# A change to a kernel

A Trainium2 kernel in raw Bass. Each change is traced through the code before it is run; then its result is given, and at the end why.

## The inputs

From the reference program:

~~~python
D_MODEL = 1024
BATCH = 1
SEQ = 512
DEPTH = 1
CHUNK = 64
N_META = 16
Q_BLOCK = 128
EPS = 1e-6
ROPE_THETA = 10000.0
CONV_W = 256
CONV_K = 3
MLA_HEADS = 8
QK_NOPE = 64
QK_ROPE = 32
QK_HEAD = QK_NOPE + QK_ROPE
V_HEAD = 64
MLA_W = MLA_HEADS * V_HEAD
Q_RANK = 256
KV_RANK = 128
RET_HEADS = 4
RET_HEAD = 64
RET_W = RET_HEADS * RET_HEAD
D_MIX = CONV_W + MLA_W + RET_W
IN_SPLITS = (CONV_W, CONV_W, CONV_W, CONV_W, Q_RANK, KV_RANK, QK_ROPE, MLA_W, RET_W, RET_W, RET_W, RET_W)
D_IN = int(np.sum(IN_SPLITS))
IN_OFFSETS = tuple(int(o) for o in np.cumsum(IN_SPLITS)[:-1])
MIX_WIDTH = D_MODEL
ATTN_WIDTH = MIX_WIDTH // 2
CONV_WIDTH = MIX_WIDTH - ATTN_WIDTH
HEAD_DIM = 64
N_HEADS = ATTN_WIDTH // HEAD_DIM
DILATED_PATTERNS = ((128, 1), (512, 4), (2048, 16))
CONV_KERNEL = 31
N_EXPERTS = 16
CAPACITY_FACTOR = 2
D_FF_EXPERT = 2816
NEG_INF = -1e30
IN_COLS = 3 * ATTN_WIDTH + 2 * CONV_WIDTH
_drawn_inputs = setup_inputs
def setup_inputs(seed=0):
    out = dict(first_inputs(seed))
    for name, value in second_inputs(seed + 1).items():
        if name != "x":
            out[name + "_2"] = value
    return out
def setup_inputs(seed=0):
    import zlib
    import numpy as np
    out = dict(_drawn_inputs(seed))
    spreads = {}
    factors = {'conv_b': 5.803,
     'q_a_norm': 8.0,
     'kv_a_norm': 6.714,
     'q_norm': 8.0,
     'k_norm': 8.0,
     'ret_norm': 3.117,
     'norm1_g_2': 4.703,
     'q_norm_g_2': 8.0,
     'k_norm_g_2': 8.0,
     'conv_dw_b_2': 5.858,
     'conv_ln_g_2': 13.539,
     'conv_ln_b_2': 8.0,
     'norm2_g_2': 4.129}
    for name, (base, spread) in spreads.items():
        noise = np.random.default_rng([zlib.crc32(name.encode()), seed]).standard_normal(out[name].shape)
        drawn = base * np.exp(spread * noise) if base else spread * noise
        out[name] = __import__('jax').numpy.asarray(drawn.astype(out[name].dtype))
    for name, factor in factors.items():
        out[name] = (out[name] * factor).astype(out[name].dtype)
    return out
~~~

## The kernel

This version passes the check below. Parts that the changes do not touch are left out, as marked.

~~~python
from contextlib import ExitStack
import numpy as np
import concourse.bass as bass
from concourse import mybir
F32 = mybir.dt.float32
U32 = mybir.dt.uint32
ALU = mybir.AluOpType
ACT = mybir.ActivationFunctionType
AX = mybir.AxisListType
P = 128
D = 1024
KD = D // P
S = 512
NT = S // P
META = 16
LT = S + META
# ... lines 17 to 19 left out
QH, NOPE, ROPE, VH, MH = 96, 64, 32, 64, 8
RH, RD = 4, 64
C_CX, C_CB, C_CC, C_CZ, C_Q, C_KR, C_RQ, C_RV = 0, 256, 512, 768, 1024, 1408, 1952, 2464
H2, HD = 8, 64
TAPS, PAD = 31, 15
SH, CG_W = 4, 32
# ... lines 26 to 41 left out
TOTAL = 53200 + (16384 - SCRATCH) // 4
# ... lines 43 to 58 left out
    at = 0
# ... lines 60 to 70 left out
    at = 0
# ... lines 72 to 85 left out
        self.arena, self.at, self.end = arena, at, end
# ... lines 87 to 91 left out
class Own:
    def __init__(self, eng, sem):
        self.eng, self.sem, self.n = eng, sem, 0
    def __call__(self, ins):
        ins.then_inc(self.sem, 1)
# ... lines 97 to 100 left out
def build(nc, x, meta, wd, w_uq, w_ukv, w_router, w1, w3, w2, prm, ident_d, tab_d, iota_d, mask_d, out):
    with ExitStack() as ctx:
        A = ctx.enter_context(nc.sbuf_tensor("arena", [P, TOTAL], F32))
        PS = ctx.enter_context(nc.psum_tensor("PS", [P, 8, 512], F32))
        PF = PS[:, :, :].rearrange("p b c -> p (b c)")
        def sem(name):
            return ctx.enter_context(nc.semaphore(name))
        X = A[:, XOFF:XOFF + NT * D].rearrange("p (t d) -> p t d", t=NT)
        sm = Carve(A, SMALL, TOTAL)
# ... lines 110 to 139 left out
        c1 = Carve(A, 0, WS)
        UT = c1(KD * LT).rearrange("p (k c) -> p k c", k=KD)
        YT = A[:, 0:KD * S].rearrange("p (k c) -> p k c", k=KD)
# ... lines 143 to 159 left out
        UPW = A[:, PRE_AT:PRE_AT + 2 * 768 + 1024]
# ... lines 161 to 167 left out
        KT = c1(MH * LT).rearrange("p (h c) -> p h c", h=MH)
# ... lines 169 to 172 left out
        SD = [A[:, QK0:QK0 + 1792], BUFA[:, 0:1792], A[:, c1.at - 2048:c1.at - 256], A[:, BUFA_AT + 1792:BUFA_AT + 3584]]
        SCZ = A[:, QK0 + 1792:QK0 + 2816]
        RSQ = [BUFA[:, 0:512], BUFA[:, 512:1024]]
        RVAR = [BUFA[:, 1024:1536], BUFA[:, 1536:2048]]
        RFAC = [A[:, QK0:QK0 + 512], A[:, QK0 + 512:QK0 + 1024]]
        RTMP = A[:, QK0 + 1024:QK0 + 1536]
        PB = [BUFA[:, LT * i:LT * (i + 1)] for i in range(4)] + [A[:, QK0 + LT * i:QK0 + LT * (i + 1)] for i in range(2)]
        PT = [a.rearrange("p (f c) -> p f c", f=2) for a in (A[:, QK0 + 2 * LT:QK0 + 2 * LT + 1024], SCR)]
        PM0 = QK0 + 2 * LT + 1024
        PM = [A[:, PM0 + P * i:PM0 + P * (i + 1)] for i in range(2)]
        PTM = A[:, PM0 + 256:PM0 + 384]
        VM = A[:, PM0 + 384:PM0 + 896]
        KRG = c1(160).rearrange("p (t c) -> p t c", t=5)
        REP = c1(P)
        c2 = Carve(A, KD * LT, YT2_AT)
        U2f = c2(2048)
        U2 = [U2f[:, 0:D], U2f[:, D:2 * D]]
        UT2 = c2(KD * S).rearrange("p (k c) -> p k c", k=KD)
        CU2 = c2(4 * CW).rearrange("p (b c) -> p b c", b=4)
        CA = c2(4 * S).rearrange("p (b c) -> p b c", b=4)
        SCB = [c2(512), c2(512)]
        LV, LY, LA = c2(512), c2(512), c2(512)
        XN, XT1, XT2, XSQ = c2(512), c2(512), c2(512), c2(512)
        V2 = c2(NT * 512)
        QT2, KT2 = (c2(4 * S).rearrange("p (j c) -> p j c", j=4) for _ in range(2))
        SM = [A[:, 512 * i:512 * (i + 1)] for i in range(6)]
# ... lines 199 to 204 stand in the diff
        RG += [c2(RW) for _ in range(2)]
        DWD = [PT2.rearrange("p f c -> p (f c)"), c2(1024), U2f[:, 0:1024], U2f[:, 1024:2048]]
        LSQ = U2f.rearrange("p (b c) -> p b c", b=4)
        RING = [A[:, i * 2 * FF:(i + 1) * 2 * FF] for i in range(PAIRS)]
        PRE_IN = [A[:, WS:WS + FF], A[:, PRE_AT:PRE_AT + FF]]
        W2R = A[:, W2_AT:W2_AT + 2 * RH2].rearrange("p (h j c) -> p h j c", h=2, j=FJ)
        H2N = A[:, WS + WSLOT:WS + WSLOT + NT * D].rearrange("p (t d) -> p t d", t=NT)
        ca = Carve(A, WS, WS + WSLOT)
        S1, HH = ca(FH), ca(FH)
        HHJ = HH.rearrange("p (c j) -> p j c", j=FJ)
        HT = ca(FJ * P).rearrange("p (j c) -> p j c", j=FJ)
        cb = Carve(A, TB, TOTAL)
        SEL = cb(NT * CAP).rearrange("p (t c) -> p t c", t=NT)
        cb_g = cb.at
        G = cb(S)
        XE = cb(KD * CAP).rearrange("p (k c) -> p k c", k=KD)
        JUNK = A[:, cb_g:cb_g + D]
        YE = cb(512)
        XT = cb(512)
        H2TF = cb(D)
        H2T = H2TF.rearrange("p (k c) -> p k c", k=KD)
        AB = cb(S).rearrange("p (t c) -> p t c", t=NT)
        TRI = cb(P)
        CNT = cb(4 * NT).rearrange("p (t c) -> p t c", t=NT)
# ... lines 229 to 234 left out
        WSL = [A[:, WS + i * WSLOT:WS + (i + 1) * WSLOT] for i in range(2)]
# ... lines 236 to 240 left out
        dwd_ready tap_done conv_psum f2_psum b_exp b_one b_sig cu_done z_psum z_sq z_ms z_rs z_free zr_ready zT_psum zT_evac v_evac s2_psum nm2_ready
        p2_done pt2_psum pt2_evA pv2_psum ps2_ready yt2_evac cv_done ln_sum mean_psum cen_done lsq_done
        var_psum lv_ready lrs_done ly_ready y2_done op2_psum xo2_done h2n_ready h2T_psum h2T_ready lg_psum
        lg_sub lg_exp aff_ready ab_ready abT_psum cnt_done rank_done gates_ready sel_ready aux_ready gx_psum idg_psum idg_ready xt_ready xT_psum xe_ready s1_done hh_done
        ring_used ht_psum ht_evD ht_evA ye_ready sc_psum sc_add sc_copy out_done act_own dve_own gp_own""".split()
        s = {n: sem(n) for n in names}
        x_in = [sem(f"x_in{i}") for i in range(5)]
        ws_in = [sem(f"ws_in{i}") for i in range(2)]
        rg_in = [sem(f"rg_in{b}") for b in range(4)]
        ring_in = [sem(f"ring_in{i}") for i in range(PAIRS)]
        tail_in = [sem(f"tail_in{i}") for i in range(2)]
        pre_in = [sem(f"pre_in{i}") for i in range(2)]
        half_in = x_in[0:4]
        def place(m, first):
            return m if first and m < PRE else m - 1
        def landed(i, v, first):
            return v * 16 if i % PAIRS == PAIRS - 1 or first and i < PAIRS else v * 16 + 16
        ws_level, level = [], [0, 0]
        for g, (_, parts) in enumerate(GROUPS):
            level[g % 2] += 16 * len(parts)
            ws_level.append(level[g % 2])
        released = {0: ("lat_psum", 3), 1: ("sil_psum", 2), 2: ("e_psum", 5), 3: ("sil_psum", 6), 4: ("f_psum", 4),
                    5: ("f_psum", 8), 6: ("op_psum", 7), 7: ("op_psum", 8), 8: ("f2_psum", 4), 9: ("f2_psum", 8),
                    10: ("z_psum", 4), 11: ("z_psum", 8), 12: ("z_psum", 12)}
        def group(g):
            n = sum(c for _, c in GROUPS[g][1])
            return WSL[g % 2][:, 0:KD * n].rearrange("p (k c) -> p k c", k=KD)
        def score_banks(i):
            t = TURNS[i // MH]
# ... lines 270 to 275 stand in the diff
        def toks(t):
            return (t * P, P) if t < NT else (S, META)
        def ucol(t):
            return META + t * P if t < NT else 0
        UTX = UT[:, :, META:LT]
        LAT0 = META + 256
        block = ctx.enter_context(nc.Block())
        @block.sync
        def _(sp):
            def load_group(g):
                if g >= 2:
                    name, v = released[g - 2]
                    sp.wait_ge(s[name], v)
                at = 0
                for c, n in GROUPS[g][1]:
                    sp.dma_start(group(g)[:, :, at:at + n],
                                 wd[GROUPS[g][0]].rearrange("(k p) c -> p k c", p=P)[:, :, c:c + n]).then_inc(ws_in[g % 2], 16)
                    at += n
            sp.dma_start(X[:, 0, :], x[0:P, :]).then_inc(x_in[0], 16)
            sp.dma_start(ident, ident_d).then_inc(s["cst_in"], 16)
            for t in range(1, NT):
                sp.dma_start(X[:, t, :], x[t * P:(t + 1) * P, :]).then_inc(x_in[t], 16)
                if t == 1:
                    sp.dma_start(prm_s[:, 0:PRM_FIRST], prm[:, 0:PRM_FIRST]).then_inc(s["prm_in"], 16)
                    load_group(0)
# ... lines 301 to 325 left out
            sp.wait_ge(s["yt2_evac"], 4)
# ... lines 327 to 374 left out
        def _(gp):
# ... lines 376 to 399 left out
            gp.tensor_tensor(SQ[:, 0:512], SQ[:, 0:512], SQ[:, 512:1024], ALU.add).then_inc(s["gp_ready"], 1)
# ... lines 401 to 407 left out
            own(gp.tensor_scalar(tq_a, tq_a, HD ** -0.5, None, ALU.mult))
            own(gp.tensor_scalar(tq_b, tq_b, HD ** -0.5, None, ALU.mult))
# ... lines 410 to 419 left out
            def add_blocks(src, ready):
                for j in range(1, 4):
                    gp.wait_ge(s[ready], j + 1)
                    i = gp.tensor_tensor(LA, src[:, 0, :] if j == 1 else LA, src[:, j, :], ALU.add)
# ... lines 424 to 431 left out
        def _(act):
# ... lines 433 to 455 left out
            def rv_out(t):
                _, n = toks(t)
                act.wait_ge(s["rv_psum"], t + 1)
                act.activation(KR[0:n, t, :], PS[0:n, t % 2, 0:32], ACT.Copy)
                act.activation(RV[0:n, t * 256:(t + 1) * 256], PS[0:n, t % 2, 32:288], ACT.Copy).then_inc(s["rv_evac"], 1)
# ... lines 461 to 470 left out
            act.activation(MV, PS[:, 2, 0:288], ACT.Copy).then_inc(s["part_copy"], 1)
            rv_out(3), rv_out(4)
            act.wait_ge(s["lat_rstd"], 1)
            def evac(t):
# ... lines 475 to 480 left out
                if t < NT:
                    q = PS[:, 3:5, 0:384]
                    act.activation(QTOK[t % 2].rearrange("p (b c) -> p b c", b=2), q, ACT.Copy, scale=rstd[:, t:t + 1])
# ... lines 484 to 486 left out
                act.activation(KTOK[t % 2][0:n, :].rearrange("p (h c) -> p h c", h=MH)[:, :, 0:NOPE], kv[:, :, 0:NOPE], ACT.Copy, scale=r)
                act.activation(QSQ[0:n, 768:1280].rearrange("p (h c) -> p h c", h=MH), kv[:, :, 0:NOPE], ACT.Square, scale=r)
                act.activation(V1[0:n, t * 512:(t + 1) * 512].rearrange("p (h c) -> p h c", h=MH), kv[:, :, NOPE:128], ACT.Copy,
# ... lines 490 to 497 left out
            def qT_out(t):
                act.wait_ge(s["qT_psum"], t + 1)
                for f in range(2):
                    i = act.activation(QT[0:QH, 4 * f:4 * f + 4, t * P:(t + 1) * P],
                                       PS[0:QH, f, :].rearrange("p (h c) -> p h c", h=4), ACT.Copy, scale=prm_c("qn")[0:QH, :])
                i.then_inc(s["qT_evac"], 1)
            def rrT_out(t):
# ... lines 505 to 507 left out
                if t < NT:
                    act.activation(RQT[:, :, c:c + n], ps[:, 0:2, :], ACT.Copy)
                act.activation(RKT[:, :, c:c + n], ps[:, 2:4, 0:n], ACT.Copy).then_inc(s["rrT_evac"], 1)
# ... lines 511 to 535 left out
            act.activation(MR, PS[:, 4, 0:256], ACT.Copy).then_inc(s["part_copy"], 1)
            sil_exp(4), sil_sig(4), rrT_out(3), sil_exp(5), rrT_out(4), sil_sig(5)
            def conv_copy(b):
                act.wait_ge(s["f_psum"], 5 + 2 * b)
                act.activation(CU1[:, b, :].rearrange("p (h c) -> p h c", h=2), PS[:, 2:4, 0:LH], ACT.Copy).then_inc(s["cc_evac"], 1)
# ... lines 541 to 560 left out
            def pt_out(n):
# ... lines 562 to 565 left out
                act.activation(PT[n % 2][:, :, 0:c], PS[:, 4:6, 0:c], ACT.Copy).then_inc(s["pt_evac"], 1)
# ... lines 567 to 588 left out
            def zT_out(i):
# ... lines 590 to 592 left out
                act.activation(dst[:, :, t * P:(t + 1) * P], PS[:, i % 2, :].rearrange("p (j c) -> p j c", j=4), ACT.Copy)\
                    .then_inc(s["zT_evac"], 1)
            for i in range(2 * NT):
# ... lines 596 to 600 left out
                rsqrt_seed(rs[i % 2][:, 0:8], ms[i % 2][:, 0:8], 1.0 / HD).then_inc(s["z_rs"], 1)
# ... lines 602 to 608 left out
                    act.wait_ge(s["lv_ready"], 1)
                    own(act.activation(LY, LV, ACT.Ln))
                    own.settle()
                    act.activation(LY, LY, ACT.Exp, scale=-0.5).then_inc(s["lrs_done"], 1)
            def ln_exp(j):
                act.wait_ge(s["ly_ready"], j + 1)
                if j >= 2:
                    act.wait_ge(s["y2_done"], j - 1)
                act.activation(SCB[j % 2], CA[:, j, :], ACT.Exp, scale=-1.0).then_inc(s["sil_exp"], 1)
            def ln_sig(j):
                act.wait_ge(s["sil_one"], 9 + j)
                own(act.activation(SCB[j % 2], SCB[j % 2], ACT.Ln))
                own.settle()
                act.activation(SCB[j % 2], SCB[j % 2], ACT.Exp, scale=-1.0).then_inc(s["sil_sig"], 1)
            def v_out(t):
                act.wait_ge(s["z_psum"], 2 * NT + 1 + t)
                act.activation(V2[:, t * 512:(t + 1) * 512], PS[:, 4 + t % 4, :], ACT.Copy).then_inc(s["v_evac"], 1)
            ln_exp(0), ln_exp(1), ln_sig(0), ln_sig(1)
            zT_out(2 * NT - 1)
            ln_exp(2), v_out(0), ln_exp(3), ln_sig(2), ln_sig(3)
            for t in range(1, NT - 1):
                v_out(t)
            def probs2(i):
                act.wait_ge(s["nm2_ready"], i + 1)
                act.activation(SM[i % 6], SM[i % 6], ACT.Exp, scale=-1.0, bias=nmax[:, i % 4:i % 4 + 1],
# ... lines 634 to 645 stand in the diff
                if n == 0:
# ... lines 647 to 653 stand in the diff
            def h2n_out(t):
                act.activation(H2N[:, t, :].rearrange("p (k q) -> p k q", k=KD), X[:, t, :].rearrange("p (q k) -> p k q", k=KD), ACT.Copy, scale=rstd[:, t:t + 1]).then_inc(s["h2n_ready"], 1)
            for t in range(NT):
                if t == NT - 1:
                    act.wait_ge(s["op2_psum"], 7)
                    h2n_out(0), h2n_out(1), h2n_out(2)
                act.wait_ge(s["xo2_done"], 2 * t + 2)
                own(act.activation(JUNK, X[:, t, :], ACT.Square, accum_out=stat[:, t:t + 1]))
                own.settle()
                rsqrt_seed(rstd[:, t:t + 1], stat[:, t:t + 1], 1.0 / D).then_inc(s["ustat"], 1)
                if t < NT - 1:
                    act.wait_ge(s["part_psum"], 3 + t)
                    act.activation(LGQ, PS[:, 7, P:2 * P], ACT.Copy).then_inc(s["part_copy"], 1)
                act.wait_ge(s["lg_sub"], t + 1)
                act.activation(AEX[:, t, :], PS[:, 7, t * E:(t + 1) * E], ACT.Exp, scale=rstd[:, t:t + 1], bias=NMX[:, t:t + 1],
                               accum_out=ESUM[:, t:t + 1]).then_inc(s["lg_exp"], 1)
            h2n_out(NT - 1)
            act.preload_act_table(ACT.Silu)
            def gather_copy(e, halves):
                w = 512 // halves
                for a in range(halves):
                    act.wait_ge(s["gx_psum"], 2 * e + (a + 1) * (3 - halves))
                    act.activation(XT[:, a * w:(a + 1) * w], PS[:, 7 - a, 0:w], ACT.Copy).then_inc(s["xt_ready"], 3 - halves)
            def expert(e, first, last_one):
                act.wait_ge(s["ring_used"], e * CHUNKS + KD)
# ... lines 679 to 684 left out
                act.activation(HT[:, 0:4, :], PF[:, 0:4 * P].rearrange("p (j c) -> p j c", j=4), ACT.Copy).then_inc(s["ht_evA"], 1)
                if last_one:
                    for n in LAST_ACT:
                        act.wait_ge(s["sc_psum"], e * (2 * NT) + n + 1)
                        act.activation(X[:, n // 2, n % 2 * 512:n % 2 * 512 + 512], PS[:, LAST_BANK[n], :], ACT.Copy).then_inc(s["sc_copy"], 1)
# ... lines 690 to 695 left out
        def _(dve):
            own = Own(dve, s["dve_own"])
            def refine(y, sums, inv_n, have_v=None, signal=None):
                n, w = y.shape
                v, a = var[0:n, 0:w], newt[0:n, 0:w]
                if have_v is None:
                    own(dve.tensor_scalar(v, sums, inv_n, EPS, ALU.mult, ALU.add))
# ... lines 703 to 706 left out
                i = dve.scalar_tensor_tensor(y, a, 1.5, y, ALU.add, ALU.mult)
# ... lines 708 to 751 left out
            own(dve.tensor_scalar(var[:, 0:4], PS[:, 7, 32:36], 1.0 / 256, EPS, ALU.mult, ALU.add))
            own(dve.tensor_scalar(var[:, 4:8], PS[:, 7, 36:40], 1.0 / 128, EPS, ALU.mult, ALU.add))
            own(dve.tensor_scalar(var[0:META, 8:9], PS[0:META, 7, 40:41], 1.0 / 128, EPS, ALU.mult, ALU.add))
# ... lines 755 to 759 left out
            own(dve.tensor_reduce(krs, KRQ, AX.X, ALU.add))
# ... lines 761 to 765 left out
            own(dve.tensor_tensor(KRG, KRQ, KRT, ALU.add))
            def reduce_heads(t):
# ... lines 768 to 772 left out
                own(dve.tensor_reduce(m[0:n, 8:16], QSQ[0:n, 768:1280].rearrange("p (h c) -> p h c", h=MH), AX.X, ALU.add))
                if t < NT:
                    own(dve.tensor_reduce(m[:, 0:8], QSQ[:, 0:768].rearrange("p (h c) -> p h c", h=MH), AX.X, ALU.add))
                own.settle()
                dve.tensor_scalar(m[0:n, 8:16], m[0:n, 8:16], krs[0:n, t:t + 1], None, ALU.add).then_inc(s["ms_ready"], 1)
            def apply_heads(t):
# ... lines 779 to 784 left out
                if t < NT:
# ... lines 786 to 798 left out
                    dve.tensor_tensor(q[:, :, 64:96], t1, t2, ALU.add).then_inc(s["q_ready"], 1)
# ... lines 800 to 810 left out
            def rotate(t):
# ... lines 812 to 827 left out
                dve.tensor_tensor(t1, t1, t2, ALU.add).then_inc(s["rr_ready"], 1)
            def silu_one(i, e):
                dve.wait_ge(s["sil_exp"], i + 1)
                dve.tensor_scalar(e, e, 1.0e18, 1.0, ALU.min, ALU.add).then_inc(s["sil_one"], 1)
# ... lines 832 to 846 left out
            def ret_decay(i):
                h, b = 2 * (i // 10) + i % 2, i // 2 % 5
                dve.wait_ge(s["rs_psum"], i + 1)
                if b < NT:
                    n = S - b * P
                    o = [0, 512, 896, 1152][b]
                    ins = dve.tensor_tensor(SD[h][:, o:o + n], PS[:, i % 2, 0:n], dec[:, h, 0:n], ALU.mult)
                else:
                    ins = dve.tensor_tensor(SD[h][0:META, 1280:1792], PS[0:META, i % 2, :], dec[0:META, h, META:LT], ALU.mult)
                ins.then_inc(s["ret_s"], 1)
# ... lines 857 to 867 left out
            def ret_var(j):
                dve.wait_ge(s["ro_ms"], j + 1)
                dve.tensor_scalar(RVAR[j], PS[:, j, :], EPS, None, ALU.add).then_inc(s["ro_v"], 1)
            def ret_norm(j):
# ... lines 872 to 877 left out
                own(dve.scalar_tensor_tensor(RFAC[j], RTMP, 1.5, RFAC[j], ALU.add, ALU.mult))
# ... lines 879 to 896 left out
            def conv_ops():
# ... lines 898 to 901 left out
                for j in range(3):
                    for b in range(2):
                        w = prm_c("cw", b * 3 + j)
                        if j == 0:
                            own(dve.tensor_scalar(acc[b], CU1[:, b, 0:S], w, prm_c("cb", b), ALU.mult, ALU.add))
                        else:
                            own.settle(conv_last[b])
                            own(dve.scalar_tensor_tensor(acc[b], CU1[:, b, j:j + S], w, acc[b], ALU.mult, ALU.add))
# ... lines 910 to 964 left out
            def residual(q):
                t, n = TURNS[q // 2], q % 2
                dve.wait_ge(s["op_psum"], q + 1)
                xs = X[:, t, n * 512:(n + 1) * 512]
                dve.tensor_tensor(xs, xs, PS[:, out_bank(q), :], ALU.add).then_inc(s["xo_done"], 1)
# ... lines 970 to 993 left out
            def taps(b, j0, j1):
                at = SH * NPE
                for j in range(j0, j1):
                    if j == 0:
                        dve.wait_ge(s["cu_done"], b + 1)
                        dve.wait_ge(s["gp_ready"], 4)
                        i = dve.tensor_scalar(CA[:, b, :], CU2[:, b, at:at + S], prm_c("dwt", VTAPS * b), prm_c("dwb", b), ALU.mult, ALU.add)
                    else:
                        own.settle()
                        i = dve.scalar_tensor_tensor(CA[:, b, :], CU2[:, b, at + j:at + j + S], prm_c("dwt", VTAPS * b + j), CA[:, b, :],
                                                     ALU.mult, ALU.add)
# ... lines 1005 to 1008 left out
            def glu_one(j):
                dve.wait_ge(s["b_exp"], j + 1)
                dve.tensor_scalar(SCB[j % 2], SCB[j % 2], 1.0e18, 1.0, ALU.min, ALU.add).then_inc(s["b_one"], 1)
# ... lines 1012 to 1024 left out
            def ln_affine(j):
# ... lines 1026 to 1029 left out
                dve.tensor_scalar(CA[:, j, :], CA[:, j, :], prm_c("lng", j), prm_c("lnb", j), ALU.mult, ALU.add).then_inc(s["ly_ready"], 1)
            def ln_one(j):
                dve.wait_ge(s["sil_exp"], 9 + j)
                dve.tensor_scalar(SCB[j % 2], SCB[j % 2], 1.0e18, 1.0, ALU.min, ALU.add).then_inc(s["sil_one"], 1)
            def ln_out(j):
                dve.wait_ge(s["sil_sig"], 9 + j)
                dve.wait_ge(s["ly_ready"], j + 1)
                dve.tensor_tensor(YT2[:, 4 + j, :], SCB[j % 2], CA[:, j, :], ALU.mult).then_inc(s["y2_done"], 1)
            for i in range(2 * NT):
# ... lines 1039 to 1043 left out
                dve.tensor_reduce(ms[i % 2][:, 0:8], XSQ.rearrange("p (h c) -> p h c", h=H2), AX.X, ALU.add).then_inc(s["z_ms"], 1)
                dve.wait_ge(s["z_rs"], i + 1)
                dve.wait_ge(s["z_ms"], i + 1)
                refine(rs[i % 2][:, 0:8], ms[i % 2][:, 0:8], 1.0 / HD)
                xn = XN.rearrange("p (h c) -> p h c", h=H2)
                t1 = XT1.rearrange("p (h c) -> p h c", h=H2)
                t2 = XT2.rearrange("p (h c) -> p h c", h=H2)
                dve.tensor_tensor(xn, PS[:, 4 + i % 4, :].rearrange("p (h c) -> p h c", h=H2), bc(rs[i % 2][:, 0:8], HD), ALU.mult)\
# ... lines 1052 to 1055 left out
                own(dve.tensor_tensor(t1, xn, rows(ta[:, t, :], H2), ALU.mult))
                own(dve.tensor_tensor(t2[:, :, 0:32], xn[:, :, 32:64], rows(tb[:, t, 0:32], H2), ALU.mult))
                own(dve.tensor_tensor(t2[:, :, 32:64], xn[:, :, 0:32], rows(tb[:, t, 32:64], H2), ALU.mult))
                own.settle()
                dve.tensor_tensor(t1, t1, t2, ALU.add).then_inc(s["zr_ready"], 1)
                if i < 3:
                    taps(3, [2, 8, 13][i], [8, 13, VTAPS][i])
                if i < 4:
                    dve.wait_ge(s["tap_done"], i + 1)
                    dve.wait_ge(s["conv_psum"], i + 1)
                    dve.tensor_tensor(CA[:, i, :], CA[:, i, :], PS[:, 2 + i % 2, :], ALU.add).then_inc(s["cv_done"], 1)
                if i == 4:
                    dve.wait_ge(s["mean_psum"], 1)
                    dve.wait_ge(s["cv_done"], 4)
                    for j in range(4):
                        dve.tensor_tensor(CA[:, j, :], CA[:, j, :], PS[:, 2, :], ALU.subtract).then_inc(s["cen_done"], 1)
                if i == 6:
                    dve.wait_ge(s["var_psum"], 1)
                    dve.tensor_scalar(LV, PS[:, 3, :], EPS, None, ALU.add).then_inc(s["lv_ready"], 1)
                if i == 7:
                    dve.wait_ge(s["lrs_done"], 1)
                    dve.wait_ge(s["lv_ready"], 1)
                    own(dve.tensor_tensor(LA, LY, LY, ALU.mult))
                    own.settle()
                    own(dve.scalar_tensor_tensor(LA, LA, -0.5, LV, ALU.mult, ALU.mult))
                    own.settle()
                    own(dve.scalar_tensor_tensor(LY, LA, 1.5, LY, ALU.add, ALU.mult))
                    own.settle()
                    ln_affine(0), ln_affine(1)
# ... lines 1085 to 1091 stand in the diff
                if i >= 4:
                    dve.wait_ge(s["p2_done"], i - 3)
                dve.tensor_tensor_reduce(out=SM[i % 6], in0=PS[:, 2 * (i // 2 % 2) + i % 2, :], in1=cm[:, S - P - t * P:2 * S - P - t * P], scale=-1.0,
                                         scalar=3.0e38, op0=ALU.add, op1=ALU.min, accum_out=nmax[:, i % 4:i % 4 + 1]).then_inc(s["nm2_ready"], 1)
            def norm_p2(n):
                li = linv[:, 2 * n:2 * n + 2]
                dve.wait_ge(s["p2_done"], 2 * n + 2)
                own(dve.reciprocal(li, lsum[:, 2 * n:2 * n + 2]))
                own.settle()
                for f in range(2):
                    p = SM[(2 * n + f) % 6]
                    ins = dve.tensor_scalar(p, p, li[:, f:f + 1], None, ALU.mult)
                ins.then_inc(s["ps2_ready"], 1)
            row_max2(0), row_max2(1)
            for n in range(NT * 4):
                norm_p2(n)
                if n + 1 < NT * 4:
                    row_max2(2 * n + 2), row_max2(2 * n + 3)
            def residual2(i):
# ... lines 1111 to 1117 stand in the diff
                    dve.wait_ge(s["lg_psum"], t)
                dve.tensor_tensor(H2T[:, 4 * f:4 * f + 4, :], PS[:, 4 + f, :].rearrange("p (k c) -> p k c", k=4),
                                  bc(prm_c("n2g", 4 * f, 4), P), ALU.mult).then_inc(s["h2T_ready"], 1)
            def row_rstd(t):
                dve.wait_ge(s["ustat"], 9 + t + 1)
                refine(rstd[:, t:t + 1], stat[:, t:t + 1], 1.0 / D)
            def logit_max(t):
                dve.wait_ge(s["lg_psum"], t + 1)
                own(dve.tensor_reduce(NMX[:, t:t + 1], PS[:, 7, t * E:(t + 1) * E], AX.X, ALU.max, negate=True))
                own.settle()
                dve.tensor_tensor(NMX[:, t:t + 1], NMX[:, t:t + 1], rstd[:, t:t + 1], ALU.mult).then_inc(s["lg_sub"], 1)
            def affinities(t):
                dve.wait_ge(s["lg_exp"], t + 1)
                own(dve.reciprocal(EINV[:, t:t + 1], ESUM[:, t:t + 1]))
                own.settle()
                dve.tensor_scalar(AB[:, t, :], AEX[:, t, 0:1].to_broadcast([P, P]), EINV[:, t:t + 1], None, ALU.mult).then_inc(s["ab_ready"], 1)
                dve.tensor_scalar(AFF[:, t, :], AEX[:, t, :], EINV[:, t:t + 1], None, ALU.mult).then_inc(s["aff_ready"], 1)
            def count(t, c, bank, c0, c1, op, value, into):
                return dve.tensor_scalar(into[:, 0:c1 - c0], PS[:, bank, c0:c1], value[:, t, :], None, op, ALU.add, accum_out=CNT[:, t, c:c + 1])
            def count_equal(t, bank, value, into):
                return dve.scalar_tensor_tensor(into[:, 0:P], PS[:, bank, t * P:(t + 1) * P], value[:, t, :], TRI, ALU.is_equal, ALU.mult,
                                                accum_out=CNT[:, t, 2:3])
            def count_early(t, bank, value, into):
                m = (NT - 1) * P
                if t >= 1:
# ... lines 1143 to 1145 left out
            def count_last_tile(e, bank, value):
# ... lines 1147 to 1153 left out
                dve.tensor_reduce(RANK, CNT, AX.X, ALU.add).then_inc(s["rank_done"], 1)
# ... lines 1155 to 1207 left out
            def expert(e, last_one):
# ... lines 1209 to 1224 left out
                for n in LAST_DVE if last_one else range(2 * NT):
                    t, d = n // 2, n % 2
                    dve.wait_ge(s["sc_psum"], e * (2 * NT) + n + 1)
                    xs = X[:, t, d * 512:(d + 1) * 512]
                    b = LAST_BANK[n] if last_one else [3, 4, 5, 7][n % 4]
                    dve.tensor_tensor(xs, xs, PS[:, b, :], ALU.add).then_inc(s["sc_add"], 1)
# ... lines 1231 to 1236 left out
        def _(pe):
# ... lines 1238 to 1279 left out
            def quarters(dst, lhs, rhs):
                for k in range(KD):
                    q = 32 * (k % 4)
                    i = pe.matmul(dst[q:q + 32], lhs(k), rhs(k), start=k < 4, stop=k >= 4, skip_group_check=True)
# ... lines 1284 to 1329 left out
            def ret_qk(t):
# ... lines 1331 to 1336 left out
                wg = group(2)
                project(PS[:, 2, :], lambda k: UT[:, k, c:c + n], lambda k: wg[:, k, :], "e_psum")
# ... lines 1339 to 1341 left out
            def gate_in(i):
# ... lines 1343 to 1350 left out
                wg, at = (w1g, 288 + i * P) if i < 2 else (group(3), (i - 2) * P)
                project(PS[:, SIL_BANK[i], :], lambda k: wg[:, k, at:at + P], lambda k: UTX[:, k, :], "sil_psum")
# ... lines 1353 to 1380 left out
            def ret_out(j):
                pe.wait_ge(s["ret_s"], 10 * j + 10)
                pe.wait_ge(s["sil_done"], 6 - j)
                for b in range(5):
                    for f in range(2):
                        h = 2 * j + f
                        if b < NT:
                            i = pe.matmul(PS[64 * f:64 * f + 64, 6 + j, b * P:S], RV[:, b * 256 + h * 64:b * 256 + h * 64 + 64],
                                          SD[h][:, [0, 512, 896, 1152][b]:][:, 0:S - b * P], start=b == 0, stop=False, skip_group_check=True)
                        else:
                            i = pe.matmul(PS[64 * f:64 * f + 64, 6 + j, :], RV[0:META, 1024 + h * 64:1088 + h * 64], SD[h][0:META, 1280:1792],
                                          start=False, stop=True, skip_group_check=True)
# ... lines 1393 to 1397 left out
            def scores(i):
# ... lines 1399 to 1404 left out
                ins = pe.matmul(PS[:, b, 0:m], q, KT[0:QH + NT, h, 0:m], start=True, stop=True)
                if n > m:
                    ins = pe.matmul(PS[:, b + 1, 0:n - m], q, KT[0:QH + NT, h, m:n], start=True, stop=True)
                ins.then_inc(s["s_psum"], 1)
            def conv_project(n, k):
                wg = group(4 + n // 4)
                blk = (n % 2) * 256 + ((n % 4) // 2) * P
                if n >= 4:
                    for h in range(2):
                        i = pe.matmul(PS[:, 2 + 2 * (n % 2) + h, 0:LH], wg[:, k, blk:blk + P], UT[:, k, META - 2 + h * LH:META - 2 + (h + 1) * LH],
                                      start=k == 0, stop=k == KD - 1)
                else:
                    i = pe.matmul(PS[:, n + 2, :], wg[:, k, blk:blk + P], UTX[:, k, :], start=k == 0, stop=k == KD - 1)
# ... lines 1418 to 1459 left out
            def values(n):
# ... lines 1461 to 1466 left out
                for b in range(t + 1):
                    for f in range(2):
                        h = 2 * j + f
                        i = pe.matmul(PS[64 * f:64 * f + 64, 6 + k % 2, j * P:(j + 1) * P], V1[:, b * 512 + h * VH:b * 512 + (h + 1) * VH],
                                      PT[n % 2][:, f, b * P:(b + 1) * P], start=j == 0 and b == 0, stop=False, skip_group_check=True)
                if j == 3:
                    pe.wait_ge(s["ptm_evac"], k + 2)
                    for m in range(4):
                        i = pe.matmul(PS[:, 6 + k % 2, m * P:(m + 1) * P], VM[:, m * P:(m + 1) * P], PTM, start=False, stop=True, skip_group_check=True)
# ... lines 1476 to 1481 left out
            def out_project(q, k0, k1):
                t, n = TURNS[q // 2], q % 2
                if q < 2 and k0 == 0:
                    pe.wait_ge(ws_in[(6 + n) % 2], ws_level[6 + n])
                if q in (2, 6) and k0 == 0:
                    pe.wait_ge(s["yo_free"], q // 2 + 1)
                if q >= 4 and k0 == 0:
                    pe.wait_ge(s["xo_done"], q - 3 if q < 6 else q - 1)
                wg = group(6 + n)
                for k in range(k0, k1):
                    i = pe.matmul(PS[:, out_bank(q), :], YT[:, k, t * P:(t + 1) * P] if k < 6 else SRZ[:, (k - 6) * 512 + t * P:(k - 6) * 512 + (t + 1) * P],
                                  wg[:, k, :], start=k == 0, stop=k == KD - 1)
# ... lines 1494 to 1534 left out
            def conv_in2(j, f, c0, c1):
# ... lines 1536 to 1538 left out
                wg = group(g)
                i = project(PS[:, (2 * j + f) % 4, c0:c1], lambda k: wg[:, k, blk:blk + P], lambda k: UT2[:, k, c0:c1])
# ... lines 1541 to 1549 left out
            pe.wait_ge(s["xo_done"], 2 * NT)
            for j in range(1, 4):
                if j >= 2:
                    pe.wait_ge(s["cu_done"], j - 1)
                conv_in2(j, 0, 0, S), conv_in2(j, 1, 0, S)
            def turn_z(i):
                pe.wait_ge(s["zr_ready"], i + 1)
                if i >= 2:
                    pe.wait_ge(s["zT_evac"], i - 1)
                else:
                    pe.wait_ge(s["cu_done"], 4)
                for j in range(4):
                    ins = pe.transpose(PS[:, i % 2, j * P:(j + 1) * P], XT1[:, j * P:(j + 1) * P], ident)
                ins.then_inc(s["zT_psum"], 1)
            def conv(b):
                pe.wait_ge(rg_in[b], 16 * 4 * SH)
                pe.wait_ge(s["dwd_ready"], b + 1)
                if b < 2:
                    pe.wait_ge(s["cu_done"], 4)
                else:
                    pe.wait_ge(s["cv_done"], b - 1)
                for q in range(NPE):
                    for i in range(4):
                        n = q * 4 + i
                        ins = pe.matmul(PS[CG_W * i:CG_W * (i + 1), 2 + b % 2, :], DWD[b][:, n * CG_W:(n + 1) * CG_W],
# ... lines 1575 to 1581 stand in the diff
                    pe.matmul(PS[:, 2 * (n % 2) + f, :], QT2[64 * f:64 * f + 64, j, t * P:(t + 1) * P], KT2[64 * f:64 * f + 64, j, :],
                              start=True, stop=True).then_inc(s["s2_psum"], 1)
            for i in range(3 * NT):
                g, t = 10 + i // NT, i % NT
                if t == 0:
                    pe.wait_ge(ws_in[g % 2], ws_level[g])
                if i >= 4:
                    pe.wait_ge(s["z_free"], i - 3)
                if i == 3 * NT - 1:
                    pe.wait_ge(s["zT_evac"], 2 * NT)
                    pe.wait_ge(s["lv_ready"], 1)
                    scores2(0), scores2(1)
                wg = group(g)
                project(PS[:, 4 + i % 4, :], lambda k: UT2[:, k, t * P:(t + 1) * P], lambda k: wg[:, k, :], "z_psum")
                if 1 <= i <= 2 * NT:
                    turn_z(i - 1)
                if i < 4:
                    conv(i)
                if i == 4:
                    pe.wait_ge(s["cv_done"], 4)
                    pe.wait_ge(s["ln_sum"], 1)
                    pe.matmul(PS[:, 2, :], LN_ONES, LA, start=True, stop=True).then_inc(s["mean_psum"], 1)
                if i == 6:
                    pe.wait_ge(s["ln_sum"], 2)
                    pe.matmul(PS[:, 3, :], LN_ONES, LA, start=True, stop=True).then_inc(s["var_psum"], 1)
            def turn_p2(n):
                pe.wait_ge(s["ps2_ready"], n + 1)
                if n >= 1:
                    pe.wait_ge(s["pt2_evA"], n)
                for f in range(2):
# ... lines 1612 to 1627 stand in the diff
                t, n = i // 2, i % 2
# ... lines 1629 to 1656 stand in the diff
                pe.wait_ge(s["xo2_done"], 2 * t + f + 1)
                if t >= 1:
                    pe.wait_ge(s["h2T_ready"], 2 * (t - 1) + f + 1)
                for k in range(4 * f, 4 * f + 4):
                    i = pe.transpose(PS[:, 4 + f, (k % 4) * P:(k % 4 + 1) * P], X[:, t, k * P:(k + 1) * P], ident)
                i.then_inc(s["h2T_psum"], 1)
            def logits(t, f):
                pe.wait_ge(s["h2T_ready"], 2 * t + f + 1)
                for k in range(4 * f, 4 * f + 4):
                    i = pe.matmul(PS[:, 7, t * E:(t + 1) * E], H2T[:, k, :], wr[:, k, 0:E], start=k == 0, stop=k == KD - 1, skip_group_check=True)
                if f == 1:
                    i.then_inc(s["lg_psum"], 1)
            def logit_quarters(t):
                pe.wait_ge(s["h2T_ready"], 2 * t + 2)
                quarters(PS[:, 7, P:2 * P], lambda k: wr[:, k, :], lambda k: H2T[:, k, :])
            def logits_of(t):
                pe.wait_ge(s["part_copy"], 3 + t)
                pe.matmul(PS[:, 7, t * E:(t + 1) * E], LGQ, stack, start=True, stop=True, skip_group_check=True).then_inc(s["lg_psum"], 1)
            def turn_own(t, bank):
                return pe.transpose(PS[:, bank, t * P:(t + 1) * P], AB[:, t, :], ident)
            def turn_aff(t):
                pe.wait_ge(s["ab_ready"], t + 1)
                turn_own(t, 6).then_inc(s["abT_psum"], 1)
            for t in range(NT):
                if t >= 1:
                    out_project2(2 * t, 0, 4)
                    router_turn(t - 1, 1)
                    out_project2(2 * t, 4, KD)
                else:
                    out_project2(0, 6, KD)
                if t >= 1:
                    logit_quarters(t - 1)
                    out_project2(2 * t + 1, 0, 2)
                    logits_of(t - 1)
                    out_project2(2 * t + 1, 2, 4)
                else:
                    out_project2(2 * t + 1, 0, 4)
                router_turn(t, 0)
                if t >= 1:
                    turn_aff(t - 1)
                out_project2(2 * t + 1, 4, KD)
# ... lines 1698 to 1707 left out
            def gather(e, halves):
                w = 512 // halves
                for a in range(halves):
                    for t in range(NT):
                        pe.wait_ge(s["sel_ready"], e * NT + t + 1)
                        for f in range(2):
                            i = pe.matmul(PS[64 * f:64 * f + 64, 7 - a, 0:w], SEL[:, t, :], H2N[:, t, f * 512 + a * w:f * 512 + (a + 1) * w],
                                          start=t == 0, stop=t == NT - 1, skip_group_check=True)
                    i.then_inc(s["gx_psum"], 3 - halves)
            def slots(e):
                pe.wait_ge(s["aux_ready"], e + 1)
                pe.wait_ge(s["xe_ready"], 2 * e + 2)
                for t in range(NT):
                    for f in range(2):
                        i = pe.matmul(PS[64 * f:64 * f + 64, 7, 0:2], SEL[:, t, :], AUXE[:, t, :],
                                      start=t == 0, stop=t == NT - 1, skip_group_check=True)
# ... lines 1724 to 1731 left out
            def up13(e, third, first, last_one):
                bank = 3 if third else 0
                for c in range(KD):
# ... lines 1735 to 1747 left out
                    for c0, w in FCH:
                        for f in range(2):
                            i = pe.matmul(PS[64 * f:64 * f + 64, bank + c0 // 512, 0:w], XE[:, k, :], slot[:, f * FH + c0:f * FH + c0 + w],
                                          start=n % KD == 0, stop=n % KD == KD - 1, skip_group_check=True)
                    i.then_inc(s["ring_used"], 1)
            def expert(e, first, last_one):
# ... lines 1754 to 1772 left out
                def preload(n):
                    pe.matmul(PS[:, LAST_BANK[n], :], ident, X[:, n // 2, n % 2 * 512:n % 2 * 512 + 512], start=True, stop=False, skip_group_check=True)
# ... lines 1775 to 1786 left out
                for f in range(2):
                    for j in range(FJ):
                        for d in range(2):
# ... lines 1790 to 1797 left out
                            ins = pe.matmul(PS[64 * d:64 * d + 64, 6, :], HT[:, j, 64 * f:64 * f + 64], W2R[:, f, j, d * 512:(d + 1) * 512],
                                            start=f == 0 and j == 0, stop=f == 1 and j == FJ - 1, skip_group_check=True)
                            if at in CHUNK_TO:
                                ins.then_inc(s["ring_used"], 1)
# ... lines 1802 to 1807 left out
                for n in range(2 * NT):
# ... lines 1809 to 1812 left out
                    pe.matmul(PS[:, b, :], G[64 * d:64 * d + 64, t * P:(t + 1) * P], YE[64 * d:64 * d + 64, :],
                              start=fresh, stop=True, skip_group_check=last_one).then_inc(s["sc_psum"], 1)
# ... lines 1815 to 1821 left out
def _tables():
# ... lines 1823 to 1835 left out
    for names, dim, pos in ((("mcc", "mss"), ROPE, pos1), (("rcc", "rss"), RD, pos1), (("bcc", "bss"), HD, pos2)):
# ... lines 1837 to 1860 left out
        at, n = PRM[name]
# ... lines 1862 to 1907 left out
~~~

## The check

Each version is built for the chip and then run in the instruction-level simulator with its race detector on. The run must end, and the outputs must be finite and agree with the reference within bounds. A version can fail by a data race, a semaphore race, a deadlock, NaN or inf, wrong values, a read of memory that it has not written, or a refusal by the build. The simulator fills memory that was never written with NaN and refuses most reads of bytes that still belong to an earlier tile.

## Change 1, to the kernel above

~~~diff
--- before.py
+++ after.py
@@ -199,6 +199,7 @@
         PT2 = c2(1024).rearrange("p (f c) -> p f c", f=2)
         tq_a, tq_b, tk_a, tk_b = (c2(4 * 64).rearrange("p (t c) -> p t c", t=4) for _ in range(4))
         YT2 = A[:, YT2_AT:WS].rearrange("p (k c) -> p k c", k=KD)
+        P2T = [a.rearrange("p (u f c) -> p u f c", u=2, f=2) for a in (U2f, A[:, c2.at - 2048:c2.at])]
         LN_ONES = c2(P)
         RG = [A[:, RW * g:RW * (g + 1)] for g in range(7)]
         RG += [A[:, YT2_AT + RW * g:YT2_AT + RW * (g + 1)] for g in range(7)]
@@ -270,6 +271,8 @@
             return [2 * (i % 2), 2 * (i % 2) + 1] if t == NT - 1 else [i % 2] if t == 0 else [i % 4]
         def score_free(i):
             return max([j + 1 for j in range(i) if set(score_banks(j)) & set(score_banks(i))], default=0)
+        def turn2(n):
+            return 2 * (n // 8) + n % 2, n // 2 % 4
         def out_bank(q):
             return q - 2 if q in (2, 3) else 2 + q % 2
         SIL_BANK = [2, 7, 7, 7, 7, 6]
@@ -634,12 +637,13 @@
                                accum_out=lsum[:, i:i + 1]).then_inc(s["p2_done"], 1)
             def pt2_out(n):
                 act.wait_ge(s["pt2_psum"], n + 1)
-                if n >= 1:
-                    act.wait_ge(s["pv2_psum"], n)
-                act.activation(PT2, PS[:, 4:6, :], ACT.Copy).then_inc(s["pt2_evA"], 1)
-            def yt2_out(t):
-                act.wait_ge(s["pv2_psum"], 4 * (t + 1))
-                act.activation(YT2[:, 0:4, t * P:(t + 1) * P], PS[:, 7 - t % 2, :].rearrange("p (j c) -> p j c", j=4), ACT.Copy)\
+                if n >= 4:
+                    act.wait_ge(s["pv2_psum"], n // 2 - 1)
+                act.activation(P2T[n // 2 % 2][:, n % 2], PS[:, 4:6, :], ACT.Copy).then_inc(s["pt2_evA"], 1)
+            def yt2_out(m):
+                act.wait_ge(s["pv2_psum"], 2 * m + 2)
+                c = m // 2 * 2 * P
+                act.activation(YT2[:, m % 2 * 2:m % 2 * 2 + 2, c:c + 2 * P], PS[:, 6 + m % 2, :].rearrange("p (j c) -> p j c", j=2), ACT.Copy)\
                     .then_inc(s["yt2_evac"], 1)
             for n in range(NT * 4):
                 probs2(2 * n), probs2(2 * n + 1)
@@ -647,7 +651,7 @@
                     v_out(NT - 1)
                 if n >= 1:
                     pt2_out(n - 1)
-                if n % 4 == 1 and n > 4:
+                if n % 4 == 2 and n > 4:
                     yt2_out(n // 4 - 1)
             pt2_out(NT * 4 - 1)
             yt2_out(NT - 1)
@@ -1085,7 +1089,7 @@
             ln_one(0), ln_affine(2), ln_one(1), ln_out(0), ln_affine(3), ln_out(1)
             ln_one(2), ln_one(3), ln_out(2), ln_out(3)
             def row_max2(i):
-                t = i // H2
+                t = turn2(i // 2)[0]
                 dve.wait_ge(s["s2_psum"], i + 1)
                 if i >= 6:
                     dve.wait_ge(s["pt2_psum"], i // 2 - 2)
@@ -1111,7 +1115,7 @@
                 t, n = i // 2, i % 2
                 dve.wait_ge(s["op2_psum"], i + 1)
                 xs = X[:, t, n * 512:(n + 1) * 512]
-                dve.tensor_tensor(xs, xs, PS[:, (i - 1) % 4 if i else 7, :], ALU.add).then_inc(s["xo2_done"], 1)
+                dve.tensor_tensor(xs, xs, PS[:, i % 4, :], ALU.add).then_inc(s["xo2_done"], 1)
             def rowT_out2(t, f):
                 dve.wait_ge(s["h2T_psum"], 2 * t + f + 1)
                 if t >= 1:
@@ -1575,7 +1579,7 @@
                                         RG[4 * b + i][:, SH * q:SH * q + S], start=q == 0, stop=q == NPE - 1, skip_group_check=True)
                 ins.then_inc(s["conv_psum"], 1)
             def scores2(n):
-                t, j = n // 4, n % 4
+                t, j = turn2(n)
                 if n >= 2:
                     pe.wait_ge(s["nm2_ready"], 2 * n - 2)
                 for f in range(2):
@@ -1612,16 +1616,16 @@
                     for b in range(NT):
                         ins = pe.transpose(PS[:, 4 + f, b * P:(b + 1) * P], SM[(2 * n + f) % 6][:, b * P:(b + 1) * P], ident)
                 ins.then_inc(s["pt2_psum"], 1)
-            def values2(n):
-                t, j = n // 4, n % 4
-                pe.wait_ge(s["pt2_evA"], n + 1)
-                if j == 0 and t >= 2:
-                    pe.wait_ge(s["yt2_evac"], t - 1)
+            def values2(q):
+                j = q % 4
+                pe.wait_ge(s["pt2_evA"], 2 * q + 2)
+                if j % 2 == 0 and q >= 4:
+                    pe.wait_ge(s["yt2_evac"], j // 2 + 1)
                 for b in range(NT):
                     for f in range(2):
                         h = 2 * j + f
-                        ins = pe.matmul(PS[64 * f:64 * f + 64, 7 - t % 2, j * P:(j + 1) * P], V2[:, b * 512 + h * HD:b * 512 + (h + 1) * HD],
-                                        PT2[:, f, b * P:(b + 1) * P], start=b == 0, stop=b == NT - 1, skip_group_check=True)
+                        ins = pe.matmul(PS[64 * f:64 * f + 64, 6 + j // 2, j % 2 * 256:j % 2 * 256 + 256], V2[:, b * 512 + h * HD:b * 512 + (h + 1) * HD],
+                                        P2T[q % 2][:, :, f, b * P:(b + 1) * P], start=b == 0, stop=b == NT - 1, skip_group_check=True)
                 ins.then_inc(s["pv2_psum"], 1)
             pe.wait_ge(s["v_evac"], NT - 1)
             def out_project2(i, k0, k1):
@@ -1629,28 +1633,30 @@
                 if t == 0 and k0 == 0:
                     pe.wait_ge(ws_in[(13 + n) % 2], ws_level[13 + n])
                 if k0 == 0:
-                    pe.wait_ge(s["yt2_evac"], t + 1 if i else NT - 1)
-                if i >= 5 and k0 == 0:
+                    pe.wait_ge(s["yt2_evac"], 2 * (t // 2) + 2)
+                if i == 0 and k0 == 0:
+                    pe.wait_ge(s["nm2_ready"], 2 * 4 * NT - 2)
+                if i >= 4 and k0 == 0:
                     pe.wait_ge(s["xo2_done"], i - 3)
                 wg = group(13 + n)
                 for k in range(k0, k1):
-                    ins = pe.matmul(PS[:, (i - 1) % 4 if i else 7, :], YT2[:, k, t * P:(t + 1) * P], wg[:, k, :], start=k == 0, stop=k == KD - 1)
+                    ins = pe.matmul(PS[:, i % 4, :], YT2[:, k, t * P:(t + 1) * P], wg[:, k, :], start=k == 0, stop=k == KD - 1)
                 if k1 == KD:
                     ins.then_inc(s["op2_psum"], 1)
             for n in range(NT * 4):
                 if n + 2 < NT * 4:
                     scores2(n + 2)
-                if n == 1:
+                if n == 2:
                     pe.wait_ge(s["v_evac"], NT)
-                if n >= 1:
-                    values2(n - 1)
+                if n >= 2 and n % 2 == 0:
+                    values2(n // 2 - 1)
                 turn_p2(n)
                 if n == NT * 4 - 2:
                     pe.wait_ge(s["y2_done"], 4)
                     out_project2(0, 0, 3)
                 if n == NT * 4 - 1:
                     out_project2(0, 3, 6)
-            values2(NT * 4 - 1)
+            values2(NT * 2 - 1)
             pe.wait_ge(s["tab_in"], 128)
             pe.wait_ge(s["nm2_ready"], 2 * 4 * NT)
             def router_turn(t, f):
~~~

### Trace

**Step 1. The hunks.**
- Hunk 1 adds `P2T`, two [128,2,2,512] views: all of `U2f`, and the last 2048 columns carved by `c2`.
- Hunk 2 adds `turn2`: t = 2*(n//8) + n%2, j = n//2%4.
- Hunk 3 alters ACT `pt2_out` (target and `pv2_psum` level) and `yt2_out` (banks 6/7, two heads pairs by two tiles).
- Hunk 4 moves the in-loop `yt2_out` calls to n = 6, 10, 14.
- Hunk 5 changes the mask tile in `row_max2`.
- Hunk 6 makes `residual2` read bank i%4.
- Hunk 7 changes the order in `scores2`.
- Hunk 8 rewrites `values2`, `out_project2` (banks, waits) and the PE loop.

**Step 2. Which bytes is `P2T`?** `PT2` takes 1024 columns, then four tables of 4*64 take 1024. `YT2` does not come from `c2`. So `P2T[1]` is exactly `PT2` plus `tq_a`…`tk_b`. No space is added. `P2T[0]` shares bytes with `LSQ`, `DWD[2]` and `DWD[3]`, and `P2T[1]` with `DWD[0]`.

**Step 3. Are the old users finished?** The first write is `pt2_out(0)`, behind `pt2_psum` 1. That transpose waits `ps2_ready`, from DVE code after the eight z turns. The z turns read the tables, and i = 6 there waits `var_psum`, whose matmul waits `ln_sum` 2, after the LSQ sum. The conv matmuls are earlier on PE and signal `conv_psum`, which DVE waits for. All printed readers are ordered. Lines 301-325 of the SP queue are left out, so an early DMA into `U2f` cannot be checked. The printed `sp.wait_ge(s["yt2_evac"], 4)` still comes after every `values2`.

**Step 4. `P2T` ring.** `P2T[n // 2 % 2][:, n % 2]` gives n = 0,1 to half 0 and n = 2,3 to half 1. At n = 4 and 5 the wait is `pv2_psum` 1, which is q = 0, the reader of half 0. At n = 14 it is 6, which is q = 5, the reader of half 1. The ring is covered. `values2(q)` waits `pt2_evA` 2q+2, both halves written.

**Step 5. Indices.** Turn 0 is (t0, j0), turn 1 (t1, j0), turn 2 (t0, j1), turn 8 (t2, j0). Both turns of q share j = q%4. The rhs `[:, :, f, b*P:(b+1)*P]` is [128,2,128], or 256 columns in order (tile, query). The output is 256 columns at j%2*256 of bank 6+j//2, within one bank. `yt2_out(m)` reads two j blocks and writes columns m//2*256 onward, so tile t lands at t*128. The mask tile comes from `turn2(i // 2)[0]`, the same t that `scores2` uses. The values agree.

**Step 6. Accumulation bits.** Each (q, f) runs `start=b == 0` through b = 3 before the next q. The f = 0 and f = 1 groups lie in different quadrants. By the Trainium skill's PSUM page a first matmul clears bits over the bank in the written quadrants and leaves data, so the finished j = 0 columns survive j = 1.

**Step 7. Does the loop block?** PE issues `values2(0)` at n = 2 and `values2(6)` at n = 14. ACT's `yt2_out(0)` at n = 6 needs `pv2_psum` 2, issued by PE at n = 4. `yt2_out(2)` at n = 14 needs 6, issued at n = 12. PE's q = 4 at n = 10 needs `yt2_evac` 1, from ACT n = 6; q = 6 at n = 14 needs 2, from ACT n = 10. `values2(1)` needs `pt2_out(3)`, whose transpose is PE n = 3. No cycle appears. `v_evac` NT is waited at n = 2, before the first value matmul, and ACT gives it at n = 0.

**Step 8. Output projection banks 0 to 3.** i = 0 waits `nm2_ready` 30, so row maxima 28 and 29 have read banks 0 and 1. DVE produces these before `ps2_ready` 15, which PE already waited for. Banks 2 and 3 come after the wait for 32. i = 4 waits `xo2_done` 1, the reader of bank 0, and i = 7 waits 4. `residual2` uses the same i%4. YT2 tiles 0 and 1 need `yt2_evac` 2 (m = 0, 1); tiles 2 and 3 need 4. These close.

**Step 9. Who next writes banks 6 and 7?** The last evacuation, `yt2_out(3)`, now reads `PS[:, 6 + m % 2, :]`, bank 7. Before the change it read 7 - 3%2 = bank 6, while the last `yt2_out` evacuation of bank 7 was `yt2_out(2)`, covered by a wait for 3. Bank 6 is next written by `turn_aff`, behind `ab_ready`, which descends from ACT's `lg_exp`. Bank 7 is next written by `logit_quarters(0)`, `PS[:, 7, P:2 * P]`, in the t = 1 trip.

**Step 10. Does PE wait for that read first?** After `values2(7)` PE waits `tab_in`, `nm2_ready` 32, `yt2_evac` 2 for i = 0 to 3 (2*(1//2)+2 = 2), `xo2_done` 1 and 2, and `h2T_ready` 2. The wait for `yt2_evac` 4 first comes at t = 2, after `logit_quarters(0)`. `pt2_evA` 16 precedes `yt2_out(3)` on ACT and proves nothing about it. `residual2` waits `op2_psum`; `rowT_out2(0, f)` prints only `h2T_psum`. None of these printed waits follows `yt2_out(3)`.

**Step 11. Could an unseen line close it?** `row_rstd(0)` waits `ustat`, which ACT raises after `yt2_out(3)`. If DVE runs it before `rowT_out2(0, 1)`, the order exists through DVE. The call order is left out, and so is the issue point of the last `tab_in` DMA. In time the ACT read very likely ends long before the logits, so values would stay right; only the ordering is missing. The bytes overlap in columns 128 to 255, and the Trainium skill calls for guarding PSUM by bank and quadrant.

**Step 12. Forecast.** Indices, rings and loop waits hold. The remaining fault is the bank 7 pair: ACT's `yt2_out(3)` read against PE's `logit_quarters(0)` write, which the printed lines leave unordered once the wait for t = 1 is 2. A data race is expected, with real doubt because the DVE call order is unseen.

Verdict before the run: it fails with a data race (chance of passing: 46 in 100).

### Result

The version failed with a data race.

~~~text
PsumBankConflict: PSUM bank conflict (core 0): PE WRITE(PS) and the earlier Activation READ(PS) both use PSUM bank 7, partitions 0-31, and nothing orders them: the earlier instruction is Activation instruction #296 and engine PE is only synchronized with Activation instructions through #295.
Prior Instruction I-1026 : ACT Activation wait:S[pv2_psum]>=8 out=[dt.float32@arena_set+30976:[[56784, 128], [512, 2], [1, 256]]] in=[dt.float32@PS_set+3584:[[4096, 128], [1, 512]], 0, 1, 0] func=ActivationFunctionType.Copy  update:S[yt2_evac]++1
Current Instruction I-4314 :  PE Matmult wait:S[h2T_ready]>=2 out=[dt.float32@PS_set+3712:[[4096, 32], [1, 128]]] in=[dt.float32@arena_set+53487:[[56784, 128], [1, 128]], dt.float32@arena_set+50222:[[56784, 128], [1, 32]]] start_tensor_calc=True stop_tensor_calc=False tile_size=(128, 32) tile_position=(0, 0) 
~~~

## Trying a fix

Step 10 of the trace found this fault. ACT #296 is `yt2_out(3)`, with its `pv2_psum` 8 wait; the PE matmul with `h2T_ready` 2 is `logit_quarters(0)`. PE knows ACT only through #295. The repair needs a `yt2_evac` 4 wait before that bank 7 write, which also precedes `turn_aff(0)` on bank 6.

~~~diff
--- before.py
+++ after.py
@@ -1675,4 +1675,5 @@
             def logit_quarters(t):
                 pe.wait_ge(s["h2T_ready"], 2 * t + 2)
+                pe.wait_ge(s["yt2_evac"], NT)
                 quarters(PS[:, 7, P:2 * P], lambda k: wr[:, k, :], lambda k: H2T[:, k, :])
             def logits_of(t):
~~~

The fourth `yt2_evac` increment comes from `yt2_out(3)` itself, so PE then follows its read. That call needs only `pv2_psum` 8, raised by `values2(7)` earlier on PE, and ACT reaches it without logits, so no cycle forms. `turn_aff(0)` comes later in the same trip. The left-out lines may still hide another reader or writer of `U2f` or banks 6 and 7; the traced indices and rings make that a modest risk. Chance of passing: 88 in 100.

The patched version passed the check.

The run confirms that `pe.wait_ge(s["yt2_evac"], NT)` closes the reported pair and that no second fault shows; the patched version was not run on a chip. It cures the fault and keeps the whole change. What it gives up is overlap of `logit_quarters(0)` with the last evacuation, which was the fault. In the two later calls of the loop the wait is already met by the wait for 4 at t = 2.

## Why change 1 failed

The deciding rule comes from the message and the Trainium skill's PSUM page: a PE write and an ACT read of one bank and quadrant must be ordered, even where their columns differ.

In the passing kernel the last `yt2_out` evacuation of bank 7 was `yt2_out(2)`, and the wait for `NT - 1` = 3 at i = 0 covered it.

On a chip an overlap in time would raise `PSUM_COLLISION` and spoil the read. Whether the two meet in time was not run.

The trace in hindsight. The verdict was right. Steps 9 and 10 decided it: bank 7 is evacuated last by `yt2_out(3)`, and PE waits only for 2 before `logit_quarters(0)`.

Step 10 misplaces one wait: "After `values2(7)` PE waits" is false for i = 0. `out_project2(0, 0, 3)` makes that wait at n = 14, before `values2(7)`; the later call has k0 = 6 and waits for nothing there. The waits for i = 1 to 3 do follow, but the one for i = 3, in `out_project2(3, 0, 2)`, comes only after `logit_quarters(0)`; the finding stands. Step 1 counts the last two hunks of the diff as one.

Step 11's doubt about the left-out DVE order is settled: no such path orders the pair. Its "very likely ends long before" is a guess about timing, not run. Step 3 left the SP lines open; the patched version passed with them unchanged.

To carry over. When a change moves an evacuation to another PSUM bank, find the next access to each bank and quadrant by another engine and check that it is ordered after the last evacuation there, by a wait for that evacuation's count or through a chain of other waits, as `turn_aff(0)` is through `ab_ready`.
